# A change to a kernel

A Trainium2 kernel in raw Bass. Each change is traced through the code before it is run; then its result is given, and at the end why.

## The inputs

From the reference program:

~~~python
D_MODEL = 2048
BATCH = 1
SEQ = 512
DEPTH = 1
DEC_BATCH = 8
DEC_SEQ = 1
PAST_LEN = 4096
PAGE_SIZE = 128
N_GROUPS = 4
G_WIDTH = D_MODEL // N_GROUPS
A_CONV = 3
RET_HEADS = 4
RET_DK = G_WIDTH // RET_HEADS
RET_DV = G_WIDTH // RET_HEADS
RET_CHUNK = 128
ROPE_BASE = 10000.0
RWKV_HEAD = 64
RWKV_HEADS = G_WIDTH // RWKV_HEAD
W_LORA = 64
A_LORA = 64
G_LORA = 128
SHIFT_W = 3 * G_WIDTH + W_LORA + A_LORA + G_LORA
RWKV_GN_EPS = 64e-5
D_CONV = 31
N_MEM = 256
XA_HEADS = 4
XA_HD = D_MODEL // XA_HEADS
D_FF = 4 * D_MODEL
A_COLS = 3 * G_WIDTH
B_COLS = 4 * G_WIDTH
C_COLS = SHIFT_W
D_COLS = 2 * G_WIDTH
P_IN = A_COLS + B_COLS + C_COLS + D_COLS
EPS = 1e-6
kernel_name = 'hybrid_parallel_groups_decoder_step'
~~~

The reference program's inputs, by name, type and shape:

~~~text
x_prompt: float32 [1, 512, 2048]
x_sample: float32 [8, 1, 2048]
mem_prompt: float32 [1, 256, 2048]
state_conv_a: float32 [1, 8, 2, 512]
state_ret: float32 [1, 8, 4, 128, 128]
state_shift: float32 [1, 8, 1792]
state_wkv: float32 [1, 8, 8, 64, 64]
state_conv_d: float32 [1, 8, 30, 512]
cache_mem_k: float32 [1, 8, 256, 4, 512]
cache_mem_v: float32 [1, 8, 256, 4, 512]
g_mix: float32 [1, 2048]
w_in: float32 [1, 2048, 6400]
conv_a_w: float32 [1, 3, 512]
mu_c: float32 [1, 1792]
w0: float32 [1, 512]
w2: float32 [1, 64, 512]
a0: float32 [1, 512]
a2: float32 [1, 64, 512]
g2: float32 [1, 128, 512]
k_k: float32 [1, 512]
k_a: float32 [1, 512]
r_k: float32 [1, 512]
lnx_g: float32 [1, 512]
lnx_b: float32 [1, 512]
conv_d_w: float32 [1, 31, 512]
conv_d_b: float32 [1, 512]
ln_d_g: float32 [1, 512]
ln_d_b: float32 [1, 512]
w_out: float32 [1, 2048, 2048]
g_xa: float32 [1, 2048]
g_mem: float32 [1, 2048]
wq_x: float32 [1, 2048, 2048]
wk_x: float32 [1, 2048, 2048]
wv_x: float32 [1, 2048, 2048]
wo_x: float32 [1, 2048, 2048]
g_mlp: float32 [1, 2048]
w_up: float32 [1, 2048, 8192]
w_down: float32 [1, 8192, 2048]
g_final: float32 [2048]
~~~

## The kernel

This version passes the check below. Parts that the changes do not touch are left out, as marked.

~~~python
from contextlib import ExitStack
import numpy as np
import concourse.bass as bass
from concourse import mybir
F32 = mybir.dt.float32
F32R = mybir.dt.float32r
ACT = mybir.ActivationFunctionType
ALU = mybir.AluOpType
AX = mybir.AxisListType.X
P = 128
DM = 2048
KT = DM // P
NP = 512
NS = 8
T = NP + NS
H2 = T // 2
NM = 256
G = 512
GT = G // P
UK = 8
RING = 4
NA_T, NB_T, NC_T, ND_T = 12, 16, 14, 8
IN_T = NA_T + NB_T + NC_T + ND_T
C0, B0, D0, A0 = 0, NC_T, NC_T + NB_T, NC_T + NB_T + ND_T
FB = 8
FT = 4 * DM // P // FB
U_KV = 0
U_IN = U_KV + 2 * 2 * KT
U_OUT = U_IN + 2 * IN_T
U_Q = U_OUT + 2 * KT
U_O = U_Q + 2 * KT
U_MLP = U_O + 2 * KT
UNITS = U_MLP + FB * (2 * FT + KT)
CH = 64
LEVELS = 6
RC = 128
TAPS = 31
RWKV_EPS = 64e-5
EPS = 1e-6
PRM = {}
# ... lines 41 to 46 left out
PRM_W = _col
def constants():
# ... lines 49 to 54 left out
    blk = np.zeros((P, P), f)
# ... lines 56 to 72 left out
    same = blk > 0
    c["m_lt"] = (same & (s[:, None] < s[None, :])).astype(f)
    c["m_le"] = (s[:, None] <= t[None, :]).astype(f)
    lv = []
    for l in range(LEVELS):
        b = 1 << l
        lv.append((same & ((s[None, :] // b) % 2 == 1) & (s[:, None] // b == s[None, :] // b - 1)).astype(f))
# ... lines 80 to 90 left out
CST = {}
# ... lines 92 to 95 left out
CST_W = _col
W_COLS = 38400
OFF_X = 2 * KT * T
OFF_RSTD = OFF_X + KT * T
OFF_ACC = OFF_RSTD + T
OFF_SQ = OFF_ACC + T
OFF_STG = OFF_SQ + 2 * T
OFF_MISC = OFF_STG + 2 * T
OFF_Y = W_COLS - KT * T
XA_SCALE = float(512) ** -0.5
LD_SCALE = -float(np.exp(-0.5))
class Lane:
    def __init__(self, eng, sem):
        self.eng, self.sem, self.n, self.base = eng, sem, 0, 0
    def done(self, ins):
        self.n += 1
        ins.then_inc(self.sem, 1)
        self.eng.wait_ge(self.sem, self.base + self.n)
    def tell(self, ins, sem, value):
        ins.then_inc(sem, 1)
        self.eng.wait_ge(sem, value)
def program(nc, A, O):
    ctx = ExitStack()
    with ctx:
        sems = {}
        def S(name):
            if name not in sems:
                sems[name] = ctx.enter_context(nc.semaphore(name))
            return sems[name]
        def at(kind, name):
            parts = ("mem", "x", "o", "m", "f") if kind in ("sq", "acc") else ("mem", "x", "y", "o", "a", "m")
            return parts.index(name) * (KT + (kind == "acc"))
        def sb(name, shape, dt=F32):
            return ctx.enter_context(nc.sbuf_tensor(name, shape, dt))
# ... lines 130 to 133 left out
        ident, ones, swap, blk, eye2 = (sb(n, [P, CST[n][1]]) for n in ("ident", "ones", "swap", "blk", "eye2"))
        m_lt, m_le, m_lv, notfirst, epst = (sb(n, [P, CST[n][1]]) for n in ("m_lt", "m_le", "m_lv", "notfirst", "eps"))
        with nc.sbuf_tensor("work", [P, W_COLS], F32) as work:
# ... lines 137 to 140 left out
        with nc.sbuf_tensor("uh", [P, FT, T], F32R) as uh, nc.sbuf_tensor("ul", [P, FT, T], F32R) as ul:
# ... lines 142 to 144 left out
        sb("after", [P, 2 * FT * T - 2 * KT * NM])
        gp = ctx.enter_context(nc.psum_tensor("gp", [P, 2, 2, 512], F32))
        mp = ctx.enter_context(nc.psum_tensor("mp", [P, 4, 512], F32))
        pt = nc.dram_tensor("proj_scratch", [P, IN_T, T], F32, kind="Internal").ap()
        vt = nc.dram_tensor("v_scratch", [P, 2, DM], F32, kind="Internal").ap()
        xt = nc.dram_tensor("x_scratch", [P, KT, T], F32, kind="Internal").ap()
        def wk(off, *dims):
            n = int(np.prod(dims))
            v = work[:, off:off + n]
            if len(dims) == 2:
                v = v.rearrange("p (a b) -> p a b", a=dims[0])
            if len(dims) == 3:
                v = v.rearrange("p (a b c) -> p a b c", a=dims[0], b=dims[1])
            if len(dims) == 4:
                v = v.rearrange("p (a b c d) -> p a b c d", a=dims[0], b=dims[1], c=dims[2])
            return v
        def pr(name, j):
            c = PRM[name][0] + j
            return prm[:, c:c + 1]
        X = wk(OFF_X, KT, T)
# ... lines 165 to 170 left out
        Y = wk(OFF_Y, KT, T)
        def halves(ap):
            return ap.rearrange("p (h t) -> p h t", h=2)
        def tile(ap, n):
            if isinstance(n, int):
                return ap[:, n, :]
            return ap[:, bass.ds(n, 1), :].rearrange("p a t -> p (a t)")
        def gphalf(par):
            return gp[:, par, :, 0:H2]
# ... lines 180 to 182 left out
        NORMS = {"d": 0, "b": 1, "c": 2}
        PER_NORM = {"src": (1, 1, 1), "mean": (1, GT, GT), "var": (1, GT, GT), "std": (1, GT, GT), "xc": (GT, GT, GT), "sq": (GT, GT, GT)}
        def base(tag, what):
            return sum(PER_NORM[what][:NORMS[tag]])
        def norm_pe(pe, tag, lhsT, src, sqt, joint):
            pe.wait_ge(S("norm_src"), base(tag, "src") + 1)
            mean, var = (0, "norm_mean", src), (2, "norm_var", sqt)
            steps = [(j, *x) for x in (mean, var) for j in range(GT)] if joint else [(j, *x) for j in range(GT) for x in (mean, var)]
            for j, bank, sem, m in steps:
                if bank == 0 and not joint and j:
                    pe.wait_ge(S("norm_xc"), base(tag, "xc") + j)
                if bank == 2:
                    pe.wait_ge(S("norm_sq"), base(tag, "sq") + j + 1)
                    if not joint and j:
                        pe.wait_ge(S("norm_std"), base(tag, "std") + j)
                for h, (c0, c1) in enumerate(two_halves):
                    last = nc.tensor.matmul(mp[:, bank + h, 0:H2], lhsT[:, :], m[:, j, c0:c1],
                                            start=(j == 0 or not joint), stop=(j == GT - 1 or not joint))
                if not joint or j == GT - 1:
                    last.then_inc(S(sem), 1)
        def norm_act(act, tag, src, sqt, n, eps, joint):
            for j in range(GT):
                act.wait_ge(S("norm_xc"), base(tag, "xc") + j + 1)
                nc.scalar.activation(sqt[:, j, :], src[:, j, :], ACT.Square).then_inc(S("norm_sq"), 1)
                if not joint:
                    act.wait_ge(S("norm_var"), base(tag, "var") + j + 1)
                    nc.scalar.activation(halves(sqt[:, j, :]), mp[:, 2:4, 0:H2], ACT.Sqrt, scale=1.0 / n,
                                         bias=epst[:, eps:eps + 1]).then_inc(S("norm_std"), 1)
            if joint:
                act.wait_ge(S("norm_var"), base(tag, "var") + 1)
                nc.scalar.activation(halves(sqt[:, 0, :]), mp[:, 2:4, 0:H2], ACT.Sqrt, scale=1.0 / n,
                                     bias=epst[:, eps:eps + 1]).then_inc(S("norm_std"), 1)
        def norm_dve(dve, lane, tag, src, sqt, n, joint):
            for j in range(GT):
                dve.wait_ge(S("norm_mean"), base(tag, "mean") + (1 if joint else j + 1))
                nc.vector.scalar_tensor_tensor(out=halves(src[:, j, :]), in0=mp[:, 0:2, 0:H2], scalar=-1.0 / n,
                                               in1=halves(src[:, j, :]), op0=ALU.mult, op1=ALU.add).then_inc(S("norm_xc"), 1)
                if not joint:
                    dve.wait_ge(S("norm_std"), base(tag, "std") + j + 1)
                    lane.done(nc.vector.reciprocal(sqt[:, j, :], sqt[:, j, :]))
                    dve.wait_ge(S("norm_xc"), base(tag, "xc") + j + 1)
                    lane.done(nc.vector.tensor_tensor(src[:, j, :], src[:, j, :], sqt[:, j, :], ALU.mult))
            if joint:
                dve.wait_ge(S("norm_std"), base(tag, "std") + 1)
                dve.wait_ge(S("norm_xc"), base(tag, "xc") + GT)
                lane.done(nc.vector.reciprocal(sqt[:, 0, :], sqt[:, 0, :]))
                for j in range(GT):
                    lane.done(nc.vector.tensor_tensor(src[:, j, :], src[:, j, :], sqt[:, 0, :], ALU.mult))
# ... lines 231 to 236 left out
        def d_pe(pe):
            norm_pe(pe, "d", ones, d_c, d_t, True)
# ... lines 239 to 331 left out
        def bank(n, *dims):
            v = mp[:, n, 0:int(np.prod(dims))]
            return v.rearrange("p (a b) -> p a b", a=dims[0]) if len(dims) == 2 else v
        def b_act(act, lane):
            for s_ in ("a_done", "d_done"):
                act.wait_ge(S(s_), 1)
            act.wait_ge(S("mix_stored"), 16 * (1 + GT + 2))
            act.dma_start(b_in, pt[:, B0:B0 + NB_T, :]).then_inc(S("b_loaded"), 16)
            for n, t in (("cos", b_cos), ("sin", b_sin), ("dmat", wk(9360, 512)), ("qdec", wk(9872, 512)),
                         ("kdec", wk(10384, 512)), ("sel", wk(10896, 1024))):
                c, w = CST[n]
                act.dma_start(t, A["consts"][:, c:c + w]).then_inc(S("b_loaded"), 16)
            act.wait_ge(S("b_rotated"), 1)
            act.dma_start(b_st, A["st_ret"]).then_inc(S("b_st_loaded"), 16)
            act.wait_ge(S("b_st_loaded"), 16)
            for h in range(GT):
                nc.scalar.activation(b_st[:, :, h, :], b_st[:, :, h, :], ACT.Copy, scale=gam[h]).then_inc(S("b_st_dec"), 1)
            act.wait_ge(S("b_s_final"), 1)
            act.dma_start(O["ret_p"], b_s).then_inc(S("mix_stored"), 16)
            act.wait_ge(S("b_st_new"), NS * GT)
            act.dma_start(O["ret_s"], b_st).then_inc(S("mix_stored"), 16)
            norm_act(act, "b", b_o, b_t, RC, 0, False)
            act.wait_ge(S("b_normed"), 1)
            nc.scalar.activation(b_t, b_g, ACT.Sigmoid).then_inc(S("b_sig"), 1)
# ... lines 356 to 468 left out
        c_r, c_k, c_v = c_xs[:, 0:GT, :], c_xs[:, GT:2 * GT, :], c_xs[:, 2 * GT:3 * GT, :]
        c_a = wk(14560, GT, T)
        c_exc = wk(16640, GT, T)
        c_kk = wk(18720, GT, T)
        c_inc = wk(20800, GT, T)
        c_t = wk(22880, GT, T)
        c_o = wk(24960, GT, T)
# ... lines 476 to 481 left out
        x_kk, x_b, x_k, x_v, x_bc, x_kc = (wk(512 * n, GT, P) for n in range(6))
        n_b, n_k, n_v, n_kk = (wk(3072 + 512 * n, GT, P) for n in range(4))
        x_A, x_B = wk(5120, GT, P), wk(5632, GT, P)
        x_RB, x_RK, r_d, r_e = (wk(6144 + 256 * n, GT, CH) for n in range(4))
        c_S = wk(13520, GT, P)
        g_in, g_ex = wk(14032, GT, CH), wk(14288, GT, CH)
        x_Al, x_M, x_W, x_Y = (wk(22880 + 512 * n, GT, P) for n in range(4))
        x_MT, x_F, x_H = (wk(28072 + 512 * n, GT, P) for n in range(3))
        g_iv = wk(29608, GT, CH)
        n_tk, n_ty = n_kk, x_Y
        def over(t, n, w):
            return t.unsqueeze(1).broadcast_to([P, n, w])
        def c_act(act, lane):
            act.wait_ge(S("b_done"), 1)
            act.wait_ge(S("mix_stored"), 16 * (1 + GT + 2 + 2))
            act.dma_start(cx_in, pt[:, C0:C0 + NC_T, :]).then_inc(S("c_loaded"), 16)
            for t, n in ((c_sh, "st_shift"), (c_wa, "lora_wa"), (c_g2, "lora_g2")):
                act.dma_start(t, A[n]).then_inc(S("c_loaded"), 16)
            act.wait_ge(S("c_loaded"), 64)
            act.dma_start(O["shift"], cx_in[:, :, NP - 1:]).then_inc(S("mix_stored"), 16)
            act.wait_ge(S("c_shifted"), NC_T)
            nc.scalar.activation(c_xs[0:64, 12, :], c_xs[0:64, 12, :], ACT.Tanh).then_inc(S("c_act0"), 1)
            nc.scalar.activation(c_sg, c_xs[:, 13, :], ACT.Sigmoid).then_inc(S("c_act0"), 1)
            for n in range(GT):
                act.wait_ge(S("c_lora"), n + 1)
                nc.scalar.activation(halves(c_exc[:, n, :]), mp[:, 0:2, 0:H2], ACT.Sigmoid, bias=pr("w0", n)).then_inc(S("c_wa"), 1)
                nc.scalar.activation(halves(c_a[:, n, :]), mp[:, 2:4, 0:H2], ACT.Sigmoid, bias=pr("a0", n)).then_inc(S("c_wa"), 1)
            for n in range(GT):
                act.wait_ge(S("c_kk2"), n + 1)
                nc.scalar.activation(halves(c_t[:, n, :]), mp[:, (n % 2) * 2:(n % 2) * 2 + 2, 0:H2], ACT.Sqrt).then_inc(S("c_kkn"), 1)
            act.wait_ge(S("mix_stored"), 16 * (1 + GT + 2 + 2 + 1))
            act.wait_ge(S("c_vectors"), 1)
            act.dma_start(cs_S, A["st_wkv"]).then_inc(S("c_st_loaded"), 16)
            nc.scalar.activation(c_exc[:, :, NP:], c_exc[:, :, NP:], ACT.Exp).then_inc(S("c_sw"), 1)
            act.wait_ge(S("c_s_new"), 1)
            act.dma_start(O["wkv_s"], cs_S).then_inc(S("mix_stored"), 16)
            act.wait_ge(S("mix_stored"), 16 * (1 + GT + 2 + 2 + 1 + 1))
            lane.tell(nc.scalar.activation(g_in[:, 0, 0:1], epst[:, 0:1], ACT.Copy), S("c_area"), 1)
            for i in range(0, NP // CH):
                ts = bass.ds(i * CH, CH)
                act.wait_ge(S("c_state"), i + 1)
                nc.scalar.activation(g_in, c_inc[:, :, ts], ACT.Exp).then_inc(S("c_g"), 1)
                nc.scalar.activation(g_iv, c_inc[:, :, ts], ACT.Exp, scale=-1.0).then_inc(S("c_g"), 1)
                nc.scalar.activation(g_ex, c_exc[:, :, ts], ACT.Exp).then_inc(S("c_g"), 1)
                act.wait_ge(S("c_tr"), i * 4 + 1)
                nc.scalar.activation(n_b, bank(0, GT, P), ACT.Copy).then_inc(S("c_na"), 1)
                act.wait_ge(S("c_tr"), i * 4 + 3)
                nc.scalar.activation(n_v, bank(2, GT, P), ACT.Copy).then_inc(S("c_na"), 1)
                act.wait_ge(S("c_Y"), i + 1)
                nc.scalar.activation(x_Y, bank(3, GT, P), ACT.Copy).then_inc(S("c_Yc"), 1)
                for l in range(1, LEVELS):
                    act.wait_ge(S("c_W"), i * (LEVELS - 1) + l)
                    nc.scalar.activation(x_W, bank(0, GT, P), ACT.Copy).then_inc(S("c_Wc"), 1)
                act.wait_ge(S("c_T"), i * 2 + 2)
                nc.scalar.activation(n_ty, bank(0, GT, P), ACT.Copy, scale=-1.0).then_inc(S("c_Tc"), 1)
                act.wait_ge(S("c_H"), i + 1)
                nc.scalar.activation(x_H, bank(3, GT, P), ACT.Copy).then_inc(S("c_Hc"), 1)
            act.wait_ge(S("c_state"), NP // CH + 1)
            act.dma_start(O["wkv_p"], c_S).then_inc(S("mix_stored"), 16)
            norm_act(act, "c", c_o, c_t, 64, 1, False)
        def c_pe(pe):
# ... lines 543 to 564 left out
            for i in range(0, NP // CH):
                def four(bk, pairs, w=P):
                    for p in range(GT):
                        for q, (a, b) in enumerate(pairs):
                            last = nc.tensor.matmul(mp[:, bk, p * w:(p + 1) * w], a(p), b(p), start=(q == 0), stop=(q == len(pairs) - 1))
                    return last
                def of(t):
                    return lambda p: t[:, p, :]
                pe.wait_ge(S("c_x"), i * 11 + 11)
                for n, x in enumerate((x_bc, x_kc, x_v, x_kk)):
                    for p in range(GT):
                        last = nc.tensor.transpose(mp[:, n, p * P:(p + 1) * P], x[:, p, :], ident[:, :])
                    last.then_inc(S("c_tr"), 1)
                pe.wait_ge(S("c_na"), i * 2 + 2)
                pe.wait_ge(S("c_nd"), i * 2 + 2)
                four(0, [(of(x_b), of(x_kk))]).then_inc(S("c_P"), 1)
                four(1, [(of(x_k), of(x_kk))]).then_inc(S("c_P"), 1)
                four(2, [(of(x_b), of(r_d))], CH).then_inc(S("c_P"), 1)
                four(3, [(of(x_k), of(r_d))], CH).then_inc(S("c_P"), 1)
                pe.wait_ge(S("c_A0"), i + 1)
                for p in range(GT):
                    last = nc.tensor.transpose(mp[:, 0, p * P:(p + 1) * P], x_Al[:, p, :], ident[:, :])
                last.then_inc(S("c_W0"), 1)
                pe.wait_ge(S("c_Pm"), i * 4 + 4)
                four(3, [(of(x_B), of(n_v))]).then_inc(S("c_Y"), 1)
                for l in range(1, LEVELS):
                    pe.wait_ge(S("c_Al"), i * (LEVELS - 1) + l)
                    pe.wait_ge(S("c_M"), i * (2 * LEVELS - 1) + 2 * l)
                    four(0, [(of(x_Al), of(x_M))]).then_inc(S("c_W"), 1)
                    pe.wait_ge(S("c_Wc"), i * (LEVELS - 1) + l)
                    if l < LEVELS - 1:
                        four(1, [(of(x_MT), of(x_W))]).then_inc(S("c_Z"), 1)
                    four(2, [(of(x_W), of(x_MT))]).then_inc(S("c_Z"), 1)
                pe.wait_ge(S("c_M"), i * (2 * LEVELS - 1) + (2 * LEVELS - 1))
                pe.wait_ge(S("c_Yc"), i + 1)
                four(0, [(of(x_MT), of(x_Y))]).then_inc(S("c_T"), 1)
                four(1, [(of(x_MT), of(n_kk))]).then_inc(S("c_T"), 1)
                pe.wait_ge(S("c_Tc"), i + 1)
                pe.wait_ge(S("c_Tk"), i + 1)
                four(2, [(of(n_tk), of(n_b))]).then_inc(S("c_F"), 1)
                four(3, [(of(n_k), of(n_v)), (of(n_b), of(n_ty))]).then_inc(S("c_H"), 1)
                four(0, [(of(n_tk), of(x_RB))], CH).then_inc(S("c_R"), 1)
                pe.wait_ge(S("c_Re"), i + 1)
                four(1, [(of(n_v), of(x_RK)), (of(n_ty), of(x_RB)), (of(c_S), of(r_e))], CH).then_inc(S("c_out"), 1)
                pe.wait_ge(S("c_Fc"), i * GT + GT)
                four(2, [(of(x_F), of(c_S))]).then_inc(S("c_new"), 1)
# ... lines 611 to 618 left out
            for n in range(GT):
                pe.wait_ge(S("c_bonus"), GT if n < 2 else GT + n - 1)
                for h, (c0, c1) in enumerate(two_halves):
                    last = nc.tensor.matmul(mp[:, (n % 2) * 2 + h, 0:H2], c_g2[:, n * P:(n + 1) * P], c_sg[:, c0:c1], start=True, stop=True)
                last.then_inc(S("c_gate"), 1)
        def c_dve(dve, lane):
            V = nc.vector
# ... lines 626 to 629 left out
            for j in range(NC_T):
                V.scalar_tensor_tensor(out=c_xs[:, j, :], in0=c_xs[:, j, :], scalar=pr("mu_c", j), in1=cx_in[:, j, :],
                                       op0=ALU.mult, op1=ALU.add).then_inc(S("c_shifted"), 1)
            dve.wait_ge(S("c_shifted"), NC_T)
            for j in range(GT):
# ... lines 635 to 654 left out
            def by_seq(t):
                return t[:, :, NP:].rearrange("p g b -> p b g").unsqueeze(3).broadcast_to([P, NS, GT, 64])
# ... lines 657 to 678 left out
            lane.done(V.memset(work[:, 0:3072], 0.0))
            lane.tell(V.memset(c_S, 0.0), S("c_state"), 1)
            eye4 = over(ident[:, :], GT, P)
            for i in range(0, NP // CH):
                ts = bass.ds(i * CH, CH)
                dve.wait_ge(S("c_g"), i * 3 + 3)
                for x, a, g in ((x_kk, c_kk, g_ex), (x_b, c_a, g_iv), (x_k, c_k, g_iv), (x_v, c_v, None)):
                    for h in range(2):
                        ps, cs_ = slice(64 * h, 64 * h + 64), slice(CH * h, CH * h + CH)
                        if g is None:
                            ins = V.tensor_copy(x[ps, :, cs_], a[ps, :, ts])
                        else:
                            ins = V.tensor_tensor(x[ps, :, cs_], a[ps, :, ts], g[ps, :, :], ALU.mult)
                        ins.then_inc(S("c_x"), 1)
                V.tensor_tensor(r_d, c_r[:, :, ts], g_in, ALU.mult).then_inc(S("c_x"), 1)
                dve.wait_ge(S("c_x"), i * 11 + 9)
                end = g_in[:, :, CH - 1:CH].broadcast_to([P, GT, P])
                V.tensor_tensor(x_bc, x_b, end, ALU.mult).then_inc(S("c_x"), 1)
                V.tensor_tensor(x_kc, x_k, end, ALU.mult).then_inc(S("c_x"), 1)
                dve.wait_ge(S("c_tr"), i * 4 + 2)
                V.tensor_copy(n_k, bank(1, GT, P)).then_inc(S("c_nd"), 1)
                dve.wait_ge(S("c_tr"), i * 4 + 4)
                V.tensor_copy(n_kk, bank(3, GT, P)).then_inc(S("c_nd"), 1)
                def masked(n, x, m, w):
                    dve.wait_ge(S("c_P"), i * 4 + (n + 1))
                    V.tensor_tensor(x, bank(n, GT, w), over(m[:, :], GT, w), ALU.mult).then_inc(S("c_Pm"), 1)
                masked(0, x_A, m_lt, P)
                dve.wait_ge(S("c_Pm"), i * 4 + 1)
                V.tensor_tensor(x_Al, x_A, over(m_lv[:, 0:P], GT, P), ALU.mult).then_inc(S("c_A0"), 1)
                dve.wait_ge(S("c_A0"), i + 1)
                V.tensor_tensor(x_MT, eye4, x_Al, ALU.subtract).then_inc(S("c_M"), 1)
                masked(1, x_B, m_lt, P)
                masked(2, x_RB, m_le, CH)
                masked(3, x_RK, m_le, CH)
                dve.wait_ge(S("c_W0"), i + 1)
                V.tensor_tensor(x_M, eye4, bank(0, GT, P), ALU.subtract).then_inc(S("c_M"), 1)
                per = 2 * LEVELS - 1
                dve.wait_ge(S("c_M"), i * per + 1)
                for l in range(1, LEVELS):
                    V.tensor_tensor(x_Al, x_A, over(m_lv[:, l * P:(l + 1) * P], GT, P), ALU.mult).then_inc(S("c_Al"), 1)
                    dve.wait_ge(S("c_M"), i * per + 2 * l)
                    if l < LEVELS - 1:
                        dve.wait_ge(S("c_Z"), i * (per - 2) + (2 * l))
                        V.tensor_tensor(x_M, x_M, bank(1, GT, P), ALU.subtract).then_inc(S("c_M"), 1)
                    else:
                        dve.wait_ge(S("c_Z"), i * (per - 2) + (2 * l - 1))
                    V.tensor_tensor(x_MT, x_MT, bank(2, GT, P), ALU.subtract).then_inc(S("c_M"), 1)
                dve.wait_ge(S("c_T"), i * 2 + 2)
                V.tensor_copy(n_tk, bank(1, GT, P)).then_inc(S("c_Tk"), 1)
                dve.wait_ge(S("c_F"), i + 1)
                for p in range(GT):
                    V.scalar_tensor_tensor(out=x_F[:, p, :], in0=ident[:, :], scalar=g_in[:, p, CH - 1:CH], in1=mp[:, 2, p * P:(p + 1) * P],
                                           op0=ALU.mult, op1=ALU.subtract).then_inc(S("c_Fc"), 1)
                dve.wait_ge(S("c_R"), i + 1)
                V.tensor_tensor(r_e, r_d, bank(0, GT, CH), ALU.subtract).then_inc(S("c_Re"), 1)
                dve.wait_ge(S("c_out"), i + 1)
                V.tensor_copy(c_o[:, :, ts], bank(1, GT, CH)).then_inc(S("c_oc"), 1)
                dve.wait_ge(S("c_new"), i + 1)
                dve.wait_ge(S("c_Hc"), i + 1)
                V.tensor_tensor(c_S, bank(2, GT, P), x_H, ALU.add).then_inc(S("c_state"), 1)
            dve.wait_ge(S("c_state"), NP // CH + 1)
            dve.wait_ge(S("c_oc"), NP // CH)
# ... lines 741 to 754 left out
        def act_mix(act, lane):
# ... lines 756 to 762 left out
            act.wait_ge(S("mix_stored"), 16 * (1 + GT + 2 + 2 + 1 + 1 + 1))
        def pe_mix(pe):
            d_pe(pe)
            pe.wait_ge(S("d_done"), 1)
            b_pe(pe)
            pe.wait_ge(S("b_done"), 1)
            c_pe(pe)
        def dve_mix(dve, lane):
            d_dve(dve, lane)
            a_dve(dve, lane)
            b_dve(dve, lane)
            c_dve(dve, lane)
        HT = KT // 4
        NT = NP // P
        PH = 2 * HT
        NBUF = 5
        EV_Q = 2 * KT + IN_T + KT + 2
# ... lines 780 to 791 left out
        def piece(kind, h, i):
            return 16 * h + i + 8 * (kind == "v")
# ... lines 794 to 815 left out
        def act_sample_exp(act, h):
            act.wait_ge(S("s_bias"), h + 1)
            nc.scalar.activation(s_r, mp[:, 3, 0:NM], ACT.Exp, scale=XA_SCALE, bias=s_m[:, 1:2],
                                 accum_out=s_m[:, 2:3]).then_inc(S("s_exp"), 1)
# ... lines 820 to 912 left out
        def dve_norm(dve, lane, h):
            V = nc.vector
# ... lines 915 to 920 left out
        def dve_probs(dve, h):
            dve.wait_ge(S("t_tr"), h + 1)
            nc.vector.tensor_copy(p_t, mp[:, 0:2, :]).then_inc(S("t_pt"), 1)
        def dve_out(dve, h):
            for d in range(HT):
                dve.wait_ge(S("t_o"), h * HT + d + 1)
                nc.vector.tensor_copy(Y[:, h * HT + d, 0:NP], mp[:, d % 2, :]).then_inc(S("t_out"), 1)
        def dve_sample_norm(dve, lane, h):
            V = nc.vector
# ... lines 930 to 940 left out
        def dve_rows(dve, lane, h):
            dve.wait_ge(S("cache_used"), piece("v", h, 7) + 1)
            lane.tell(nc.vector.tensor_copy(o_r, mp[:, 2, :]), S("s_rows"), h + 1)
# ... lines 944 to 1025 left out
            def x_moving(k):
                return xh[:, k, :], xl[:, k, :]
            def m_moving(k):
                return mh[:, k, :], ml[:, k, :]
            def u_moving(k):
                return uh[:, k, :], ul[:, k, :]
            two = ((0, H2), (H2, T))
            def gemm_tile(name, n, t0, u0, moving=x_moving, cols=two, then=None):
                product(n + t0, n % 2, ((2 * (n % 2), 0), (2 * (n % 2) + 1, UK)), 2 * n + u0, moving, cols,
                        S("xl") if n == 0 else None, at("xl", name), then)
# ... lines 1036 to 1160 left out
            def turned_store(n):
                act.wait_ge(S("v_turned"), n + 1)
                act.dma_start(vt[:, :, n * P:(n + 1) * P], spare[:, n % 2, :, :]).then_inc(S(f"v_stored{n % 2}"), 16)
# ... lines 1164 to 1193 left out
            def hi_of_x(k, g):
                nc.scalar.activation(xh[:, k, :], X[:, k, :], ACT.Copy, scale=pr(g, k)).then_inc(S("xh"), 1)
# ... lines 1196 to 1297 left out
            def invert(k, n, r):
                dve.wait_ge(S("root"), k)
                lane.done(nc.vector.reciprocal(r[:, 0:n], r[:, 0:n]))
# ... lines 1301 to 1419 left out
_COLS = {"A": (0, 1536), "B": (1536, 3584), "C": (3584, 5376), "D": (5376, 6400)}
def _tiles(a):
    a = np.asarray(a)
    a = a.reshape(a.shape[:-1] + (a.shape[-1] // P, P))
    return np.moveaxis(np.moveaxis(a, -1, 0), -1, 1)
def _untile(a):
    a = np.moveaxis(np.moveaxis(a, 1, -1), 0, -1)
    return a.reshape(a.shape[:-2] + (-1,))
def _units(w, k_tiles):
    k, n = w.shape
    u = w.reshape(k_tiles // UK, UK, P, n // P, P).transpose(3, 0, 2, 1, 4)
    return u.reshape(-1, P, UK * P)
# ... lines 1432 to 1460 left out
_OUT = {"y_t": (P, KT, T), "mem_k": (P, KT, NM), "mem_v": (P, KT, NM), "conv_a_p": (P, GT, 2), "conv_a_s": (P, GT, 2, NS),
        "conv_d_p": (P, GT, TAPS - 1), "conv_d_s": (P, GT, NS, TAPS - 1), "shift": (P, NC_T, 1 + NS),
        "ret_p": (P, GT, P), "ret_s": (P, NS, GT, P), "wkv_p": (P, GT, P), "wkv_s": (P, NS * GT, 64)}
def kernel(**inputs):
# ... lines 1465 to 1468 left out
    dev_in = {n: nc.dram_tensor(f"in_{n}", a.shape, F32, kind="ExternalInput").ap() for n, a in arrays.items()}
    dev_out = {n: nc.dram_tensor(f"out_{n}", s, F32, kind="ExternalOutput").ap() for n, s in _OUT.items()}
# ... lines 1471 to 1475 left out
    wkv_p = np.stack([o["wkv_p"][64 * h:64 * h + 64, :, 64 * h:64 * h + 64] for h in range(2)], 0)
# ... lines 1477 to 1489 left out
~~~

## The check

Each version is built for the chip and then run in the instruction-level simulator with its race detector on. The run must end, and the outputs must be finite and agree with the reference within bounds. A version can fail by a data race, a semaphore race, a deadlock, NaN or inf, wrong values, a read of memory that it has not written, or a refusal by the build. The simulator fills memory that was never written with NaN and refuses most reads of bytes that still belong to an earlier tile.

## Change 1, to the kernel above

~~~diff
--- before.py
+++ after.py
@@ -70,13 +70,12 @@
     c["kdec"] = np.broadcast_to(np.stack([np.exp(lg[h] * (RC - 1 - i)) for h in range(4)], 1)[:, :, None], (P, 4, RC)).reshape(P, -1)
     s = np.arange(P) % CH
     t = np.arange(CH)
-    same = blk > 0
-    c["m_lt"] = (same & (s[:, None] < s[None, :])).astype(f)
+    c["m_lt"] = (s[:, None] < t[None, :]).astype(f)
     c["m_le"] = (s[:, None] <= t[None, :]).astype(f)
     lv = []
     for l in range(LEVELS):
         b = 1 << l
-        lv.append((same & ((s[None, :] // b) % 2 == 1) & (s[:, None] // b == s[None, :] // b - 1)).astype(f))
+        lv.append((((t[None, :] // b) % 2 == 1) & (s[:, None] // b == t[None, :] // b - 1)).astype(f))
     c["m_lv"] = np.stack(lv, 1).reshape(P, -1)
     c["notfirst"] = np.broadcast_to((np.arange(NP) % CH != 0).astype(f)[None], (P, NP))
     sel = np.zeros((P, NS, P), f)
@@ -479,16 +478,33 @@
         c_sh = wk(28584, NC_T, NS)
         cs_S, cs_p, cs_e = (wk(2048 * n, NS * GT, 64) for n in range(3))
         cs_v = wk(6144, NS * GT)
-        x_kk, x_b, x_k, x_v, x_bc, x_kc = (wk(512 * n, GT, P) for n in range(6))
-        n_b, n_k, n_v, n_kk = (wk(3072 + 512 * n, GT, P) for n in range(4))
-        x_A, x_B = wk(5120, GT, P), wk(5632, GT, P)
-        x_RB, x_RK, r_d, r_e = (wk(6144 + 256 * n, GT, CH) for n in range(4))
-        c_S = wk(13520, GT, P)
-        g_in, g_ex = wk(14032, GT, CH), wk(14288, GT, CH)
-        x_Al, x_M, x_W, x_Y = (wk(22880 + 512 * n, GT, P) for n in range(4))
-        x_MT, x_F, x_H = (wk(28072 + 512 * n, GT, P) for n in range(3))
-        g_iv = wk(29608, GT, CH)
-        n_tk, n_ty = n_kk, x_Y
+        QW = GT * CH
+        x_kk, x_b, x_k, x_bc, x_kc, g_in, g_iv, g_ex = (wk(5120 + QW * n, GT, CH) for n in range(8))
+        c_S = wk(13520, GT, CH)
+        OFF_W = ((0, 2048, 4096), (22880, OFF_Y + 8 * T, 28072))
+        w_er = tuple(tuple(wk(OFF_W[z][0] + 2 * QW * n, 2, GT, CH) for n in range(2)) for z in range(2))
+        w_nat = tuple(wk(OFF_W[z][0] + 4 * QW, 4, GT, CH) for z in range(2))
+        w_AB, w_RR, w_FR, w_MM = (tuple(wk(OFF_W[z][1] + 2 * QW * n, 2, GT, CH) for z in range(2)) for n in range(4))
+        w_Al, w_W, w_Y, w_H = (tuple(wk(OFF_W[z][2] + QW * n, GT, CH) for z in range(2)) for n in range(4))
+        w_banks = (mp[:, :, :], gp[:, :, :, :].rearrange("p a b c -> p (a b) c"))
+        NCH = NP // CH
+        STEPS, EVERY, AHEAD = 15, 8, 3
+        BY_PE = ("AB", "RR", "bk", "vk", "W0", "Y", "W1", "Z1", "W2", "Z2", "W3", "Z3", "W4", "Z4", "W5", "Z5", "T", "FR", "H", "out", "new")
+        BY_ACT = ("bk", "Y", "W1", "W2", "W3", "W4", "W5", "ty", "H")
+        BY_DVE = ("AB", "A0", "MT", "vk", "RR", "M", "A1", "A2", "U1", "A3", "U2", "A4", "U3", "A5", "U4", "U5", "tk", "FR", "o", "S")
+        GATES, SCALED = ("in", "iv", "ex"), ("kk", "b", "k", "rd", "bc", "kc", "eg")
+        def nth(table, i, what):
+            return i // 2 * len(table) + table.index(what) + 1
+        def quarter(z, n, half=None):
+            v = w_banks[z][:, n, :].rearrange("p (a g t) -> p a g t", a=2, g=GT)
+            return v if half is None else v[:, half, :, :]
+        def wkv_ticks(main, ahead):
+            for tick in range(-AHEAD, (NCH - 1) * EVERY + STEPS):
+                for i in range(NCH):
+                    if tick == i * EVERY - AHEAD:
+                        ahead(i)
+                    if 0 <= tick - i * EVERY < STEPS:
+                        main(i, i % 2, tick - i * EVERY + 1)
         def over(t, n, w):
             return t.unsqueeze(1).broadcast_to([P, n, w])
         def c_act(act, lane):
@@ -517,27 +533,35 @@
             act.dma_start(O["wkv_s"], cs_S).then_inc(S("mix_stored"), 16)
             act.wait_ge(S("mix_stored"), 16 * (1 + GT + 2 + 2 + 1 + 1))
             lane.tell(nc.scalar.activation(g_in[:, 0, 0:1], epst[:, 0:1], ACT.Copy), S("c_area"), 1)
-            for i in range(0, NP // CH):
-                ts = bass.ds(i * CH, CH)
-                act.wait_ge(S("c_state"), i + 1)
-                nc.scalar.activation(g_in, c_inc[:, :, ts], ACT.Exp).then_inc(S("c_g"), 1)
-                nc.scalar.activation(g_iv, c_inc[:, :, ts], ACT.Exp, scale=-1.0).then_inc(S("c_g"), 1)
-                nc.scalar.activation(g_ex, c_exc[:, :, ts], ACT.Exp).then_inc(S("c_g"), 1)
-                act.wait_ge(S("c_tr"), i * 4 + 1)
-                nc.scalar.activation(n_b, bank(0, GT, P), ACT.Copy).then_inc(S("c_na"), 1)
-                act.wait_ge(S("c_tr"), i * 4 + 3)
-                nc.scalar.activation(n_v, bank(2, GT, P), ACT.Copy).then_inc(S("c_na"), 1)
-                act.wait_ge(S("c_Y"), i + 1)
-                nc.scalar.activation(x_Y, bank(3, GT, P), ACT.Copy).then_inc(S("c_Yc"), 1)
+            def ahead(i):
+                ts = slice(i * CH, (i + 1) * CH)
+                if i:
+                    act.wait_ge(S("wkv_scaled"), i * len(SCALED))
+                nc.scalar.activation(g_in, c_inc[:, :, ts], ACT.Exp).then_inc(S("wkv_gates"), 1)
+                nc.scalar.activation(g_iv, c_inc[:, :, ts], ACT.Exp, scale=-1.0).then_inc(S("wkv_gates"), 1)
+                nc.scalar.activation(g_ex, c_exc[:, :, ts], ACT.Exp).then_inc(S("wkv_gates"), 1)
+            def main(i, z, step):
+                products, copies = S(f"wkv_products{z}"), S(f"wkv_copies{z}")
+                if step == 1:
+                    act.wait_ge(products, nth(BY_PE, i, "bk"))
+                    nc.scalar.activation(w_nat[z][:, 0:2, :, :], quarter(z, 0), ACT.Copy).then_inc(copies, 1)
+                if step == 2:
+                    act.wait_ge(products, nth(BY_PE, i, "Y"))
+                    nc.scalar.activation(w_Y[z], quarter(z, 1, 0), ACT.Copy).then_inc(copies, 1)
                 for l in range(1, LEVELS):
-                    act.wait_ge(S("c_W"), i * (LEVELS - 1) + l)
-                    nc.scalar.activation(x_W, bank(0, GT, P), ACT.Copy).then_inc(S("c_Wc"), 1)
-                act.wait_ge(S("c_T"), i * 2 + 2)
-                nc.scalar.activation(n_ty, bank(0, GT, P), ACT.Copy, scale=-1.0).then_inc(S("c_Tc"), 1)
-                act.wait_ge(S("c_H"), i + 1)
-                nc.scalar.activation(x_H, bank(3, GT, P), ACT.Copy).then_inc(S("c_Hc"), 1)
-            act.wait_ge(S("c_state"), NP // CH + 1)
-            act.dma_start(O["wkv_p"], c_S).then_inc(S("mix_stored"), 16)
+                    if step == 2 * l + 1:
+                        act.wait_ge(products, nth(BY_PE, i, f"W{l}"))
+                        nc.scalar.activation(w_W[z], quarter(z, 0, 0), ACT.Copy).then_inc(copies, 1)
+                if step == 13:
+                    act.wait_ge(products, nth(BY_PE, i, "T"))
+                    nc.scalar.activation(w_Y[z], quarter(z, 0, 0), ACT.Copy, scale=-1.0).then_inc(copies, 1)
+                if step == 14:
+                    act.wait_ge(products, nth(BY_PE, i, "H"))
+                    nc.scalar.activation(w_H[z], quarter(z, 0, 0), ACT.Copy).then_inc(copies, 1)
+            wkv_ticks(main, ahead)
+            for h in range(2):
+                act.wait_ge(S("wkv_updates1"), nth(BY_DVE, NCH - 1, "S"))
+                act.dma_start(O["wkv_p"][64 * h:64 * h + 64, :, 64 * h:64 * h + 64], c_S[64 * h:64 * h + 64, :, :]).then_inc(S("mix_stored"), 16)
             norm_act(act, "c", c_o, c_t, 64, 1, False)
         def c_pe(pe):
             pe.wait_ge(S("c_act0"), 2)
@@ -562,52 +586,85 @@
                 for q in range(4):
                     last = nc.tensor.matmul(mp[:, q, :], blk[:, :], work[:, 4096 + 512 * q:4096 + 512 * (q + 1)], start=True, stop=True)
                 last.then_inc(S("c_eb"), 1)
-            for i in range(0, NP // CH):
-                def four(bk, pairs, w=P):
+            def eight(z, bk, half, a, b, start=True, stop=True):
+                for p in range(GT):
+                    for h in range(2):
+                        r = slice(64 * h, 64 * h + 64)
+                        c = half * QW + p * CH
+                        last = nc.tensor.matmul(w_banks[z][r, bk, c:c + CH], a[r, p, :], b[r, p, :], start=start, stop=stop)
+                return last
+            def turn(z, bk, half, x):
+                for p in range(GT):
+                    for h in range(2):
+                        r = slice(64 * h, 64 * h + 64)
+                        c = half * QW + p * CH
+                        last = nc.tensor.matmul(w_banks[z][r, bk, c:c + CH], x[r, p, :], eye2[r, :], start=True, stop=True)
+                return last
+            def main(i, z, step):
+                products, copies, updates = S(f"wkv_products{z}"), S(f"wkv_copies{z}"), S(f"wkv_updates{z}")
+                er, nat, AB, RR, FR, MM = w_er[z][i // 2 % 2], w_nat[z], w_AB[z], w_RR[z], w_FR[z], w_MM[z]
+                n_b, n_k, n_v, n_kk = (nat[:, n, :, :] for n in range(4))
+                r_d, r_e, x_F = er[:, 1, :, :], FR[:, 1, :, :], FR[:, 0, :, :]
+                x_RB, x_RK = RR[:, 0, :, :], RR[:, 1, :, :]
+                x_M, x_MT = MM[:, 0, :, :], MM[:, 1, :, :]
+                ts = slice(i * CH, (i + 1) * CH)
+                if step == 1:
+                    pe.wait_ge(S("wkv_scaled"), i * len(SCALED) + SCALED.index("k") + 1)
+                    if i >= 2:
+                        pe.wait_ge(updates, nth(BY_DVE, i - 2, "S"))
+                    eight(z, 2, 0, x_b, x_kk)
+                    eight(z, 2, 1, x_k, x_kk).then_inc(products, 1)
+                    pe.wait_ge(S("wkv_scaled"), i * len(SCALED) + SCALED.index("rd") + 1)
+                    eight(z, 3, 0, x_b, r_d)
+                    eight(z, 3, 1, x_k, r_d).then_inc(products, 1)
+                    pe.wait_ge(S("wkv_scaled"), i * len(SCALED) + SCALED.index("kc") + 1)
+                    turn(z, 0, 0, x_bc)
+                    turn(z, 0, 1, x_kc).then_inc(products, 1)
+                    turn(z, 1, 0, c_v[:, :, ts])
+                    turn(z, 1, 1, x_kk).then_inc(products, 1)
+                if step == 2:
+                    pe.wait_ge(updates, nth(BY_DVE, i, "A0"))
+                    pe.wait_ge(copies, nth(BY_ACT, i, "bk"))
+                    turn(z, 0, 0, w_Al[z]).then_inc(products, 1)
+                    pe.wait_ge(updates, nth(BY_DVE, i, "vk"))
+                    eight(z, 1, 0, AB[:, 1, :, :], n_v).then_inc(products, 1)
+                for l in range(1, LEVELS):
+                    if step == 2 * l + 1:
+                        pe.wait_ge(updates, nth(BY_DVE, i, "A1" if l == 1 else f"U{l - 1}"))
+                        eight(z, 0, 0, w_Al[z], x_M).then_inc(products, 1)
+                    if step == 2 * l + 2:
+                        pe.wait_ge(copies, nth(BY_ACT, i, f"W{l}"))
+                        if l < LEVELS - 1:
+                            eight(z, 2, 0, x_MT, w_W[z])
+                        eight(z, 2, 1, w_W[z], x_MT).then_inc(products, 1)
+                if step == 13:
+                    pe.wait_ge(updates, nth(BY_DVE, i, "U5"))
+                    pe.wait_ge(copies, nth(BY_ACT, i, "Y"))
+                    eight(z, 0, 0, x_MT, w_Y[z])
+                    eight(z, 0, 1, x_MT, n_kk).then_inc(products, 1)
+                if step == 14:
+                    pe.wait_ge(updates, nth(BY_DVE, i, "tk"))
+                    eight(z, 1, 0, n_kk, n_b)
+                    eight(z, 1, 1, n_kk, x_RB).then_inc(products, 1)
+                    pe.wait_ge(copies, nth(BY_ACT, i, "ty"))
                     for p in range(GT):
-                        for q, (a, b) in enumerate(pairs):
-                            last = nc.tensor.matmul(mp[:, bk, p * w:(p + 1) * w], a(p), b(p), start=(q == 0), stop=(q == len(pairs) - 1))
-                    return last
-                def of(t):
-                    return lambda p: t[:, p, :]
-                pe.wait_ge(S("c_x"), i * 11 + 11)
-                for n, x in enumerate((x_bc, x_kc, x_v, x_kk)):
+                        for h in range(2):
+                            r, c = slice(64 * h, 64 * h + 64), p * CH
+                            nc.tensor.matmul(w_banks[z][r, 0, c:c + CH], n_k[r, p, :], n_v[r, p, :], start=True, stop=False)
+                            last = nc.tensor.matmul(w_banks[z][r, 0, c:c + CH], n_b[r, p, :], w_Y[z][r, p, :], start=False, stop=True)
+                    last.then_inc(products, 1)
+                if step == 15:
+                    pe.wait_ge(updates, nth(BY_DVE, i, "FR"))
+                    pe.wait_ge(S("wkv_start") if i == 0 else S(f"wkv_updates{1 - z}"), 1 if i == 0 else nth(BY_DVE, i - 1, "S"))
                     for p in range(GT):
-                        last = nc.tensor.transpose(mp[:, n, p * P:(p + 1) * P], x[:, p, :], ident[:, :])
-                    last.then_inc(S("c_tr"), 1)
-                pe.wait_ge(S("c_na"), i * 2 + 2)
-                pe.wait_ge(S("c_nd"), i * 2 + 2)
-                four(0, [(of(x_b), of(x_kk))]).then_inc(S("c_P"), 1)
-                four(1, [(of(x_k), of(x_kk))]).then_inc(S("c_P"), 1)
-                four(2, [(of(x_b), of(r_d))], CH).then_inc(S("c_P"), 1)
-                four(3, [(of(x_k), of(r_d))], CH).then_inc(S("c_P"), 1)
-                pe.wait_ge(S("c_A0"), i + 1)
-                for p in range(GT):
-                    last = nc.tensor.transpose(mp[:, 0, p * P:(p + 1) * P], x_Al[:, p, :], ident[:, :])
-                last.then_inc(S("c_W0"), 1)
-                pe.wait_ge(S("c_Pm"), i * 4 + 4)
-                four(3, [(of(x_B), of(n_v))]).then_inc(S("c_Y"), 1)
-                for l in range(1, LEVELS):
-                    pe.wait_ge(S("c_Al"), i * (LEVELS - 1) + l)
-                    pe.wait_ge(S("c_M"), i * (2 * LEVELS - 1) + 2 * l)
-                    four(0, [(of(x_Al), of(x_M))]).then_inc(S("c_W"), 1)
-                    pe.wait_ge(S("c_Wc"), i * (LEVELS - 1) + l)
-                    if l < LEVELS - 1:
-                        four(1, [(of(x_MT), of(x_W))]).then_inc(S("c_Z"), 1)
-                    four(2, [(of(x_W), of(x_MT))]).then_inc(S("c_Z"), 1)
-                pe.wait_ge(S("c_M"), i * (2 * LEVELS - 1) + (2 * LEVELS - 1))
-                pe.wait_ge(S("c_Yc"), i + 1)
-                four(0, [(of(x_MT), of(x_Y))]).then_inc(S("c_T"), 1)
-                four(1, [(of(x_MT), of(n_kk))]).then_inc(S("c_T"), 1)
-                pe.wait_ge(S("c_Tc"), i + 1)
-                pe.wait_ge(S("c_Tk"), i + 1)
-                four(2, [(of(n_tk), of(n_b))]).then_inc(S("c_F"), 1)
-                four(3, [(of(n_k), of(n_v)), (of(n_b), of(n_ty))]).then_inc(S("c_H"), 1)
-                four(0, [(of(n_tk), of(x_RB))], CH).then_inc(S("c_R"), 1)
-                pe.wait_ge(S("c_Re"), i + 1)
-                four(1, [(of(n_v), of(x_RK)), (of(n_ty), of(x_RB)), (of(c_S), of(r_e))], CH).then_inc(S("c_out"), 1)
-                pe.wait_ge(S("c_Fc"), i * GT + GT)
-                four(2, [(of(x_F), of(c_S))]).then_inc(S("c_new"), 1)
+                        for h in range(2):
+                            r, c = slice(64 * h, 64 * h + 64), p * CH
+                            nc.tensor.matmul(w_banks[z][r, 3, c:c + CH], n_v[r, p, :], x_RK[r, p, :], start=True, stop=False)
+                            nc.tensor.matmul(w_banks[z][r, 3, c:c + CH], w_Y[z][r, p, :], x_RB[r, p, :], start=False, stop=False)
+                            last = nc.tensor.matmul(w_banks[z][r, 3, c:c + CH], c_S[r, p, :], r_e[r, p, :], start=False, stop=True)
+                    last.then_inc(products, 1)
+                    eight(z, 2, 1, x_F, c_S).then_inc(products, 1)
+            wkv_ticks(main, lambda i: None)
             norm_pe(pe, "c", blk, c_o, c_t, False)
             for n in range(GT):
                 pe.wait_ge(S("c_rk"), n + 1)
@@ -676,68 +733,75 @@
                     lane.done(V.tensor_reduce(cs_v, cs_p, AX, ALU.add))
             lane.done(V.tensor_copy(c_o[:, :, NP:], sums.rearrange("p b g -> p g b")))
             dve.wait_ge(S("c_area"), 1)
-            lane.done(V.memset(work[:, 0:3072], 0.0))
-            lane.tell(V.memset(c_S, 0.0), S("c_state"), 1)
-            eye4 = over(ident[:, :], GT, P)
-            for i in range(0, NP // CH):
-                ts = bass.ds(i * CH, CH)
-                dve.wait_ge(S("c_g"), i * 3 + 3)
-                for x, a, g in ((x_kk, c_kk, g_ex), (x_b, c_a, g_iv), (x_k, c_k, g_iv), (x_v, c_v, None)):
-                    for h in range(2):
-                        ps, cs_ = slice(64 * h, 64 * h + 64), slice(CH * h, CH * h + CH)
-                        if g is None:
-                            ins = V.tensor_copy(x[ps, :, cs_], a[ps, :, ts])
+            lane.tell(V.memset(c_S, 0.0), S("wkv_start"), 1)
+            def ahead(i):
+                z, ts = i % 2, slice(i * CH, (i + 1) * CH)
+                er = w_er[z][i // 2 % 2]
+                scaled = S("wkv_scaled")
+                dve.wait_ge(S("wkv_gates"), len(GATES) * (i + 1))
+                if i:
+                    dve.wait_ge(S(f"wkv_products{1 - z}"), nth(BY_PE, i - 1, "vk"))
+                V.tensor_tensor(x_kk, c_kk[:, :, ts], g_ex, ALU.mult).then_inc(scaled, 1)
+                V.tensor_tensor(x_b, c_a[:, :, ts], g_iv, ALU.mult).then_inc(scaled, 1)
+                V.tensor_tensor(x_k, c_k[:, :, ts], g_iv, ALU.mult).then_inc(scaled, 1)
+                V.tensor_tensor(er[:, 1, :, :], c_r[:, :, ts], g_in, ALU.mult).then_inc(scaled, 1)
+                end = g_in[:, :, CH - 1:CH].broadcast_to([P, GT, CH])
+                dve.wait_ge(scaled, i * len(SCALED) + SCALED.index("b") + 1)
+                V.tensor_tensor(x_bc, x_b, end, ALU.mult).then_inc(scaled, 1)
+                dve.wait_ge(scaled, i * len(SCALED) + SCALED.index("k") + 1)
+                V.tensor_tensor(x_kc, x_k, end, ALU.mult).then_inc(scaled, 1)
+                V.tensor_tensor(er[:, 0, :, :], over(eye2[:, :], GT, CH), end, ALU.mult).then_inc(scaled, 1)
+            def main(i, z, step):
+                products, copies, updates = S(f"wkv_products{z}"), S(f"wkv_copies{z}"), S(f"wkv_updates{z}")
+                AB, RR, FR, MM = w_AB[z], w_RR[z], w_FR[z], w_MM[z]
+                x_A, x_M, x_MT = AB[:, 0, :, :], MM[:, 0, :, :], MM[:, 1, :, :]
+                eyes = over(eye2[:, :], GT, CH)
+                def both(m):
+                    return m.unsqueeze(1).unsqueeze(1).broadcast_to([P, 2, GT, CH])
+                def level(l):
+                    V.tensor_tensor(w_Al[z], x_A, over(m_lv[:, l * CH:(l + 1) * CH], GT, CH), ALU.mult).then_inc(updates, 1)
+                if step == 1:
+                    dve.wait_ge(products, nth(BY_PE, i, "AB"))
+                    V.tensor_tensor(AB, quarter(z, 2), both(m_lt[:, :]), ALU.mult).then_inc(updates, 1)
+                    dve.wait_ge(updates, nth(BY_DVE, i, "AB"))
+                    level(0)
+                    dve.wait_ge(updates, nth(BY_DVE, i, "A0"))
+                    V.tensor_tensor(x_MT, eyes, w_Al[z], ALU.subtract).then_inc(updates, 1)
+                    dve.wait_ge(products, nth(BY_PE, i, "vk"))
+                    V.tensor_copy(w_nat[z][:, 2:4, :, :], quarter(z, 1)).then_inc(updates, 1)
+                    V.tensor_tensor(RR, quarter(z, 3), both(m_le[:, :]), ALU.mult).then_inc(updates, 1)
+                if step == 2:
+                    dve.wait_ge(products, nth(BY_PE, i, "W0"))
+                    V.tensor_tensor(x_M, eyes, quarter(z, 0, 0), ALU.subtract).then_inc(updates, 1)
+                    dve.wait_ge(updates, nth(BY_DVE, i, "MT"))
+                    level(1)
+                for l in range(1, LEVELS):
+                    if step == 2 * l + 1 and l < LEVELS - 1:
+                        dve.wait_ge(products, nth(BY_PE, i, f"W{l}"))
+                        level(l + 1)
+                    if step == 2 * l + 2:
+                        dve.wait_ge(products, nth(BY_PE, i, f"Z{l}"))
+                        if l < LEVELS - 1:
+                            dve.wait_ge(updates, nth(BY_DVE, i, "M" if l == 1 else f"U{l - 1}"))
+                            V.tensor_tensor(MM, MM, quarter(z, 2), ALU.subtract).then_inc(updates, 1)
                         else:
-                            ins = V.tensor_tensor(x[ps, :, cs_], a[ps, :, ts], g[ps, :, :], ALU.mult)
-                        ins.then_inc(S("c_x"), 1)
-                V.tensor_tensor(r_d, c_r[:, :, ts], g_in, ALU.mult).then_inc(S("c_x"), 1)
-                dve.wait_ge(S("c_x"), i * 11 + 9)
-                end = g_in[:, :, CH - 1:CH].broadcast_to([P, GT, P])
-                V.tensor_tensor(x_bc, x_b, end, ALU.mult).then_inc(S("c_x"), 1)
-                V.tensor_tensor(x_kc, x_k, end, ALU.mult).then_inc(S("c_x"), 1)
-                dve.wait_ge(S("c_tr"), i * 4 + 2)
-                V.tensor_copy(n_k, bank(1, GT, P)).then_inc(S("c_nd"), 1)
-                dve.wait_ge(S("c_tr"), i * 4 + 4)
-                V.tensor_copy(n_kk, bank(3, GT, P)).then_inc(S("c_nd"), 1)
-                def masked(n, x, m, w):
-                    dve.wait_ge(S("c_P"), i * 4 + (n + 1))
-                    V.tensor_tensor(x, bank(n, GT, w), over(m[:, :], GT, w), ALU.mult).then_inc(S("c_Pm"), 1)
-                masked(0, x_A, m_lt, P)
-                dve.wait_ge(S("c_Pm"), i * 4 + 1)
-                V.tensor_tensor(x_Al, x_A, over(m_lv[:, 0:P], GT, P), ALU.mult).then_inc(S("c_A0"), 1)
-                dve.wait_ge(S("c_A0"), i + 1)
-                V.tensor_tensor(x_MT, eye4, x_Al, ALU.subtract).then_inc(S("c_M"), 1)
-                masked(1, x_B, m_lt, P)
-                masked(2, x_RB, m_le, CH)
-                masked(3, x_RK, m_le, CH)
-                dve.wait_ge(S("c_W0"), i + 1)
-                V.tensor_tensor(x_M, eye4, bank(0, GT, P), ALU.subtract).then_inc(S("c_M"), 1)
-                per = 2 * LEVELS - 1
-                dve.wait_ge(S("c_M"), i * per + 1)
-                for l in range(1, LEVELS):
-                    V.tensor_tensor(x_Al, x_A, over(m_lv[:, l * P:(l + 1) * P], GT, P), ALU.mult).then_inc(S("c_Al"), 1)
-                    dve.wait_ge(S("c_M"), i * per + 2 * l)
-                    if l < LEVELS - 1:
-                        dve.wait_ge(S("c_Z"), i * (per - 2) + (2 * l))
-                        V.tensor_tensor(x_M, x_M, bank(1, GT, P), ALU.subtract).then_inc(S("c_M"), 1)
-                    else:
-                        dve.wait_ge(S("c_Z"), i * (per - 2) + (2 * l - 1))
-                    V.tensor_tensor(x_MT, x_MT, bank(2, GT, P), ALU.subtract).then_inc(S("c_M"), 1)
-                dve.wait_ge(S("c_T"), i * 2 + 2)
-                V.tensor_copy(n_tk, bank(1, GT, P)).then_inc(S("c_Tk"), 1)
-                dve.wait_ge(S("c_F"), i + 1)
-                for p in range(GT):
-                    V.scalar_tensor_tensor(out=x_F[:, p, :], in0=ident[:, :], scalar=g_in[:, p, CH - 1:CH], in1=mp[:, 2, p * P:(p + 1) * P],
-                                           op0=ALU.mult, op1=ALU.subtract).then_inc(S("c_Fc"), 1)
-                dve.wait_ge(S("c_R"), i + 1)
-                V.tensor_tensor(r_e, r_d, bank(0, GT, CH), ALU.subtract).then_inc(S("c_Re"), 1)
-                dve.wait_ge(S("c_out"), i + 1)
-                V.tensor_copy(c_o[:, :, ts], bank(1, GT, CH)).then_inc(S("c_oc"), 1)
-                dve.wait_ge(S("c_new"), i + 1)
-                dve.wait_ge(S("c_Hc"), i + 1)
-                V.tensor_tensor(c_S, bank(2, GT, P), x_H, ALU.add).then_inc(S("c_state"), 1)
-            dve.wait_ge(S("c_state"), NP // CH + 1)
-            dve.wait_ge(S("c_oc"), NP // CH)
+                            dve.wait_ge(updates, nth(BY_DVE, i, f"U{l - 1}"))
+                            V.tensor_tensor(x_MT, x_MT, quarter(z, 2, 1), ALU.subtract).then_inc(updates, 1)
+                if step == 13:
+                    dve.wait_ge(products, nth(BY_PE, i, "T"))
+                    V.tensor_copy(w_nat[z][:, 3, :, :], quarter(z, 0, 1)).then_inc(updates, 1)
+                if step == 14:
+                    dve.wait_ge(products, nth(BY_PE, i, "FR"))
+                    V.tensor_tensor(FR, w_er[z][i // 2 % 2], quarter(z, 1), ALU.subtract).then_inc(updates, 1)
+                if step == 15:
+                    dve.wait_ge(products, nth(BY_PE, i, "out"))
+                    V.tensor_copy(c_o[:, :, i * CH:(i + 1) * CH], quarter(z, 3, 0)).then_inc(updates, 1)
+                    dve.wait_ge(products, nth(BY_PE, i, "new"))
+                    dve.wait_ge(copies, nth(BY_ACT, i, "H"))
+                    V.tensor_tensor(c_S, quarter(z, 2, 1), w_H[z], ALU.add).then_inc(updates, 1)
+            wkv_ticks(main, ahead)
+            dve.wait_ge(S("wkv_updates0"), nth(BY_DVE, NCH - 2, "S"))
+            dve.wait_ge(S("wkv_updates1"), nth(BY_DVE, NCH - 1, "S"))
             lane.tell(V.tensor_copy(work[:, 29608:29609], c_o[:, 0, 0:1]), S("norm_src"), 3)
             norm_dve(dve, lane, "c", c_o, c_t, 64, False)
             for j in range(GT):
@@ -760,7 +824,7 @@
             b_act(act, lane)
             c_act(act, lane)
             act.wait_ge(S("c_bonus"), 2 * GT)
-            act.wait_ge(S("mix_stored"), 16 * (1 + GT + 2 + 2 + 1 + 1 + 1))
+            act.wait_ge(S("mix_stored"), 16 * (1 + GT + 2 + 2 + 1 + 1 + 2))
         def pe_mix(pe):
             d_pe(pe)
             pe.wait_ge(S("d_done"), 1)
~~~

### Trace

1. The diff, in order.
- `constants`: `m_lt` and the `m_lv` levels shrink from 128 to 64 columns each; `same` goes.
- Buffers: the 128-wide block-diagonal tiles become 64-wide stacked tiles. Two sets (z = 0, 1) lie in `work`; `w_banks` adds the four `gp` banks beside the four `mp` banks. `BY_PE`, `BY_ACT`, `BY_DVE`, `nth`, `quarter` and `wkv_ticks` are new.
- `c_act`: gates in `ahead`, copies in `main`, and two `wkv_p` stores.
- `c_pe`: 64-row matmuls in `eight` and `turn`.
- `c_dve`: the 3072-column memset goes; scaling moves to `ahead`, updates to `main`.
- `act_mix`: the last `mix_stored` wait grows by 16.

2. Constants. `s` has 128 rows and `t` 64 columns, so `m_lt` is [128,64] and `m_lv` is [128,384]. `sb` takes widths from `CST`. `m_lv[:, l*CH:(l+1)*CH]` ends at 384. Could an unseen line of `constants` use `same`? Lines 80 to 90 are left out. `eye2` is also built out of sight; a [128,64] stacked identity is what `turn` and `over(eye2[:, :], GT, CH)` need.

3. Space in `work`, with QW = 256.
- z=0: `w_er` 0..1024, `w_nat` 1024..2048, AB/RR/FR/MM 2048..4096, Al/W/Y/H 4096..5120.
- Shared tiles: 5120..7168.
- z=1: `w_er` 22880..23904, `w_nat` to 24928, below `c_o` at 24960. Al/W/Y/H 28072..29096, inside the old 28072..29864.
- OFF_Y = 38400 − 8320 = 30080, so AB..MM are 34240..36288. Y tile 8 starts at 34240 and tile 12 at 36320, so only tiles 8 to 11 are touched. With four tiles per group these look like group C's own outputs, still to be written; the final stores to Y are not printed.

4. Counts per chunk.
- PE: step 1 gives AB, RR, bk, vk; step 2 W0, Y; steps 3 to 12 W1, Z1 ... W5, Z5; step 13 T; step 14 FR, H; step 15 out, new. That is 21, in table order.
- ACT: bk, Y, W1..W5, ty, H: 9.
- DVE: AB, A0, MT, vk, RR, M, A1, A2, U1, A3, U2, A4, U3, A5, U4, U5, tk, FR, o, S: 20. Step 11 emits nothing, since `l < LEVELS - 1` is false at l=5.

Chunk 2 starts at tick 16 and chunk 0 ends at tick 14, so counts of one parity never interleave.

5. Ticks and deadlock. The range is −3..70. At tick −3 ACT writes the gates of chunk 0 and DVE scales. At tick 13 the order is chunk 0 step 14, chunk 1 step 6, `ahead(2)`. PE step 1 of chunk 2 needs S of chunk 0, from tick 14. PE step 15 of chunk 1 (tick 22) needs S of chunk 0. At tick 70, chunk 7 step 15 needs `wkv_updates0` for chunk 6, value 3·20+20 = 80, from tick 62. Within a tick the dependency runs PE to ACT or DVE; PE's own waits name the preceding tick. There is no cycle.

6. Do single-buffered scaled tiles get overwritten early? DVE `ahead(i)` waits for `nth(BY_PE, i - 1, "vk")`; vk is PE's last reader of `x_kk`, and matmuls finish in order. ACT `ahead(i)` waits for `i * len(SCALED)`, 7 for chunk 1 and 49 for chunk 7, so all gate reads are over. `w_er` alternates by `i // 2 % 2`, so `ahead(2)` does not write the pair that chunk 0 uses for FR. Closed by those waits.

7. First writes. ACT no longer waits for DVE's state before the gates. They lie at 6400..7168; the sample views `cs_S`, `cs_p`, `cs_e`, `cs_v` end at 6176. `cx_in` was read before `c_shifted` = 14, and ACT also waited for the shift store and `c_vectors`. Whether `c_inc` is complete by `c_vectors` or `c_s_new` is in left-out `c_dve` lines. DVE writes 0..6400 only after `c_area`, which ACT raises after the `wkv_s` store completes.

8. Does dropping the memset expose unwritten bytes? Formerly the loop wrote only diagonal blocks of `x_kk`, `x_b`, `x_k` and `x_v`. Now each `x_*` is written on all 128 partitions × 256 columns. `eight` and `turn` write both partition halves and all four groups, so every `quarter` read is filled.

9. One DVE read deserves care: FR reads `er[:, 0]`, the seventh scaled item, while PE waits only to `kc`, the sixth. For chunks 0 to 6, ACT's next `ahead` waits for all seven and DVE then waits for its gates. Chunk 7 has no successor. There, DVE waits in step 1 on its own later increments, such as `nth(BY_DVE, i, "AB")`. The Trainium skill's VectorE page says an unguarded read-after-write is unsafe between consecutive ops and that one intervening op removes the measured effect. Dozens intervene, and a later instruction in a strict FIFO has completed. Values hold; a detector that ignores FIFO completion could object.

10. Arithmetic.
- T gives MTᵀY, negated into `w_Y`, and MTᵀ·n_kk into `w_nat[3]`.
- FR gives `eye·end − F` and `r_d − R`, matching the old `x_F` and `r_e`.
- H sums two products per group in adjacent matmuls; out sums three.
- `start=True` on the other half clears quadrants 2 and 3 only, and each sum ends before the next start in its quadrants.

The old block-diagonal products equal these per-half products.

11. PSUM reuse. PE waits for `bk` before W0 overwrites bank 0, for A1 (after M) before W1, for each W copy before Z, and for the preceding U before the next W. Step 14 waits for tk before bank 1 and for ty before bank 0 is rewritten by H. Banks 2 and 3 are reread only after U5 and RR. For `gp`, projections reach the mixers through stored and reloaded `pt`, so their evacuation should precede; those exact lines are unseen.

12. A bank question remains: after T, ACT reads `quarter(z, 0, 0)` and DVE reads `quarter(z, 0, 1)`, both in bank 0, with no wait between them. The PSUM page counts read against read in one bank and quadrant as a collision on silicon. The old code put these products in banks 0 and 1. No bytes are written, so an ordinary data-race test has nothing to flag; a bank-level test covering reads would. This stays a real risk. `eight`'s two row tiles write different quadrants, which that page measures as separate.

13. Stores. Both `wkv_p` DMAs wait for `wkv_updates1` = 80. The host uses precisely `[64h:64h+64, :, 64h:64h+64]`, so the unwritten off-diagonal output is not consumed. Six counted terms before them plus two more match the new final wait. `norm_src` 3 follows S of chunks 6 and 7, so `c_t` may reuse 22880 safely.

14. Weighing. Tables, ticks, ranges and products agree. The riskiest new access is the paired bank 0 read after T: its byte accesses are guarded by T before and by tk and ty after, but the two reads are not mutually ordered. Lesser risks are the chunk 7 `eg` read and unseen lines. The forecast is a pass, with a bank conflict the likeliest failure.

Verdict before the run: it passes the check (chance of passing: 66 in 100).

### Result

The version failed with a data race.

~~~text
PsumBankConflict: PSUM bank conflict (core 0): Activation READ(mp) and the earlier DVE READ(mp) both use PSUM bank 4, partitions 0-31, and nothing orders them: the earlier instruction is DVE instruction #604 and engine Activation is only synchronized with DVE instructions through #602.
Prior Instruction I-34395 : DVE TensorCopy wait:S[wkv_products0]>=17 out=[dt.float32@work_set+1792:[[38400, 128], [1, 256]]] in=[dt.float32@mp_set+256:[[2048, 128], [1, 256]]]  update:S[wkv_updates0]++1
Current Instruction I-31264 : ACT Activation wait:S[wkv_products0]>=17 out=[dt.float32@work_set+4608:[[38400, 128], [1, 256]]] in=[dt.float32@mp_set:[[2048, 128], [1, 256]], 0, -1, 0] func=ActivationFunctionType.Copy  update:S[wkv_copies0]++1
~~~

## Trying a fix

Step 12 found this. `wkv_products0`>=17 is T of chunk 0; the DVE copy reads `mp_set+256` into 1792 (`w_nat[0]` slot 3), the ACT copy reads `mp_set` into 4608 (`w_Y[0]`). Both use PSUM bank 4, the first `mp` bank; ACT is ordered only through #602, not #604.

~~~diff
--- before.py
+++ after.py
@@ -642,5 +642,5 @@
                     pe.wait_ge(copies, nth(BY_ACT, i, "Y"))
                     eight(z, 0, 0, x_MT, w_Y[z])
-                    eight(z, 0, 1, x_MT, n_kk).then_inc(products, 1)
+                    eight(z, 1, 1, x_MT, n_kk).then_inc(products, 1)
                 if step == 14:
                     pe.wait_ge(updates, nth(BY_DVE, i, "tk"))
@@ -790,5 +790,5 @@
                 if step == 13:
                     dve.wait_ge(products, nth(BY_PE, i, "T"))
-                    V.tensor_copy(w_nat[z][:, 3, :, :], quarter(z, 0, 1)).then_inc(updates, 1)
+                    V.tensor_copy(w_nat[z][:, 3, :, :], quarter(z, 1, 1)).then_inc(updates, 1)
                 if step == 14:
                     dve.wait_ge(products, nth(BY_PE, i, "FR"))
~~~

The product for `tk` moves to bank 1, as in the old code, so ACT and DVE read different banks. PE enters T after the Y copy and U5, so bank 1 is drained; FR rewrites it only after `tk`, and H rewrites bank 0 only after `ty`. Counts and space stay the same. The other bank reuses on both sets trace as ordered. Later code that the stopped run never reached, chunk 7's `eg` read included, remains the risk. Chance of passing: 87 in 100.

The patched version passed the check.

The run confirms that separate banks for the T products end the conflict; the patched version was not run on a chip. The patch cures the fault: ACT and DVE may still read at the same time, and only the bank of one product changes, in both sets. It adds no wait and gives up nothing of the change. Neither hunk was tested alone, and no printed line shows another such pair. For set 1 the order against the earlier users of the `gp` banks rests on left-out lines; only the passing run speaks for it.

## Why change 1 failed

The Trainium skill's PSUM page decides the case: two different engines on one bank × 32-partition quadrant collide, reads against reads and disjoint columns included. Before the change `four(1, [(of(x_MT), of(n_kk))])` and `bank(1, GT, P)` kept the two readers in different banks.

A run on the chip can go wrong if the reads overlap in time: the page reports error 1004 and wrong data for colliding readers.

The trace in hindsight. Step 12 found the exact pair and cited the rule, and kept it as "a real risk", but gave it too little weight: "No bytes are written, so an ordinary data-race test has nothing to flag". The detector here does test banks with reads included. The absence of a wait between the two engines was already established, so step 14 should have forecast a failure, not a pass at 66. Its defence, "guarded by T before and by tk and ty after", orders PE against each reader, never ACT against DVE, as step 14 itself concedes.

Step 11 looked at bank reuse by PE only. Its words that bank 2 is reread only after U5 are wrong: U1 to U5 themselves read bank 2, each after its Z product. Step 5 is also too narrow where it says that PE's waits name the preceding tick: step 1 waits for `ahead` of an earlier tick, step 13 for the Y copy of step 2, and in `ahead` DVE waits for ACT's gates within one tick. No cycle follows from these. Step 12's remark about the old banks was right. Its last sentence claims too much: the page measures different quadrants of one bank as clean for two different engines, while for two TensorE row tiles it gives only the collision in one quadrant and a vendor warning about one bank.

Step 9's possible second fault, the `er[:, 0]` read in chunk 7, stands unchanged in the patched version; the checker accepted it there.

To carry over. When products are packed into one PSUM bank, list which engine evacuates each; two different engines that use the same 32-partition quadrant of one bank need an order between them, or separate banks or quadrants, even if both only read. Two engines released by the same semaphore count, as here, are one way to lack that order.
